# A change to a kernel

A Trainium2 kernel in Tile. Each change is traced through the code before it is run; then its result is given, and at the end why.

## The inputs

From the reference program:

~~~python
D_MODEL = 1024
BATCH = 1
SEQ = 256
DEPTH = 2
HEAD_DIM = 64
ROPE_THETA = 10000.0
NORM_EPS = 1e-6
Q_BLOCK = 128
NEG_INF = -1e30
FORCE_SELECT = 1e9
NSA_HEADS = 8
NSA_KV_GROUPS = 2
NSA_HEADS_PER_GROUP = NSA_HEADS // NSA_KV_GROUPS
NSA_CMP_LEN = 32
NSA_CMP_STRIDE = 16
NSA_SEL_LEN = 64
NSA_SEL_TOPK = 16
NSA_WINDOW = 512
NSA_BRANCHES = 3
MOBA_HEADS = 8
MOBA_BLOCK = 256
MOBA_TOPK = 3
MEM_LEN = 256
MEM_HEADS = 4
RET_HEADS = 4
RET_QK_DIM = D_MODEL // RET_HEADS
RET_V_DIM = 2 * D_MODEL // RET_HEADS
RET_CHUNK = 128
NSA_Q_W = NSA_HEADS * HEAD_DIM
NSA_KV_W = NSA_KV_GROUPS * HEAD_DIM
MOBA_W = MOBA_HEADS * HEAD_DIM
MEM_W = MEM_HEADS * HEAD_DIM
RET_QK_W = RET_HEADS * RET_QK_DIM
RET_V_W = RET_HEADS * RET_V_DIM
EVEN_SPLITS = (NSA_Q_W, NSA_KV_W, NSA_KV_W, NSA_KV_W, NSA_KV_W, NSA_KV_W, NSA_KV_W,
               NSA_BRANCHES * NSA_HEADS, NSA_Q_W,
               MOBA_W, MOBA_W, MOBA_W, MOBA_W,
               MEM_W, MEM_W)
def setup_inputs(seed: int = 0) -> dict:
    key = jax.random.key(seed)
    ks = jax.random.split(key, 24)
    def nrm(k, shape, scale):
        return jax.random.normal(k, shape, jnp.float32) * scale
    def gain(k):
        return 1.0 + nrm(k, (D_MODEL,), 0.02)
    x = nrm(ks[0], (BATCH, SEQ, D_MODEL), 1.0)
    mem = nrm(ks[1], (BATCH, MEM_LEN, D_MODEL), 1.0)
    positions = jnp.broadcast_to(jnp.arange(SEQ, dtype=jnp.int32)[None, :], (BATCH, SEQ))
    cmp_in = NSA_CMP_LEN * HEAD_DIM
    return {
        'x': x,
        'mem': mem,
        'positions': positions,
        'l0_norm_g': gain(ks[2]),
        'l0_w_in': nrm(ks[3], (D_MODEL, EVEN_IN_W), D_MODEL ** -0.5),
        'l0_nsa_gate_b': nrm(ks[4], (NSA_BRANCHES * NSA_HEADS,), 0.1),
        'l0_cmp_pe_k': nrm(ks[5], (NSA_CMP_LEN, HEAD_DIM), 0.1),
        'l0_cmp_w1_k': nrm(ks[6], (NSA_CMP_LEN, HEAD_DIM, HEAD_DIM), cmp_in ** -0.5),
        'l0_cmp_w2_k': nrm(ks[7], (HEAD_DIM, HEAD_DIM), HEAD_DIM ** -0.5),
        'l0_cmp_pe_v': nrm(ks[8], (NSA_CMP_LEN, HEAD_DIM), 0.1),
        'l0_cmp_w1_v': nrm(ks[9], (NSA_CMP_LEN, HEAD_DIM, HEAD_DIM), cmp_in ** -0.5),
        'l0_cmp_w2_v': nrm(ks[10], (HEAD_DIM, HEAD_DIM), HEAD_DIM ** -0.5),
        'l0_w_mem_kv': nrm(ks[11], (D_MODEL, 2 * MEM_W), D_MODEL ** -0.5),
        'l0_w_out': nrm(ks[12], (EVEN_OUT_W, D_MODEL), EVEN_OUT_W ** -0.5),
        'l1_norm_g': gain(ks[13]),
        'l1_w_in': nrm(ks[14], (D_MODEL, ODD_IN_W), D_MODEL ** -0.5),
        'l1_w_mem_kv': nrm(ks[15], (D_MODEL, 2 * MEM_W), D_MODEL ** -0.5),
        'l1_w_out': nrm(ks[16], (ODD_OUT_W, D_MODEL), ODD_OUT_W ** -0.5),
        'mem_norm_g': gain(ks[17]),
        'final_norm_g': gain(ks[18]),
    }
def setup_inputs(seed=0):
    import zlib
    import numpy as np
    out = dict(_drawn_inputs(seed))
    spreads = {}
    factors = {'l0_norm_g': 8.0,
     'l0_nsa_gate_b': 8.0,
     'l0_cmp_pe_k': 8.0,
     'l0_cmp_pe_v': 4.818,
     'l1_norm_g': 2.733,
     'l1_w_mem_kv': 3.138,
     'mem_norm_g': 8.0,
     'final_norm_g': 2.912}
    for name, (base, spread) in spreads.items():
        noise = np.random.default_rng([zlib.crc32(name.encode()), seed]).standard_normal(out[name].shape)
        drawn = base * np.exp(spread * noise) if base else spread * noise
        out[name] = jnp.asarray(drawn.astype(out[name].dtype))
    for name, factor in factors.items():
        out[name] = (out[name] * factor).astype(out[name].dtype)
    return out
~~~

## The kernel

This version passes the check below. Parts that the changes do not touch are left out, as marked.

~~~python
from contextlib import ExitStack
import numpy as np
import concourse.bass as bass
import concourse.tile as tile
from concourse import mybir
from concourse._compat import with_exitstack
F32 = mybir.dt.float32
F32R = mybir.dt.float32r
I32 = mybir.dt.int32
AF = mybir.ActivationFunctionType
ALU = mybir.AluOpType
AX = mybir.AxisListType
P = 128
T = 256
D = 1024
KT = 8
EPS = 1e-6
NV = 8
NS = 8
NRAW = 6
CUT = 256
BANKS = {"pj": 3, "tr": 1, "s": 2, "t": 1, "o": 1}
NEG = -1e30
MAGIC = 12582912.0
PI_LO = 3.1415925
C1 = 6.28125
C2 = 0.0019350051879882812
C3 = 2 * np.pi - C1 - C2
C_ID = 0
C_CAUSAL = 128
C_CMP = 512
C_TMASK = 542
# ... lines 33 to 38 stand in the diff
V_PEK = 40
V_PEV = 72
V_END = 104
@with_exitstack
def trunk(
    ctx: ExitStack,
    tc: tile.TileContext,
    xT: bass.AP,
    memT: bass.AP,
    xtok: bass.AP,
    memtok: bass.AP,
    pos: bass.AP,
    posrow: bass.AP,
    vec: bass.AP,
    cst: bass.AP,
    decay: bass.AP,
    w1: bass.AP,
    w2: bass.AP,
    grow: bass.AP,
    w512: bass.AP,
    w280: bass.AP,
    wout: bass.AP,
    out: bass.AP,
):
    nc = tc.nc
    sb = ctx.enter_context(tc.tile_pool(name="sb", bufs=1))
    pp = ctx.enter_context(tc.tile_pool(name="pp", bufs=4, space=bass.MemoryType.PSUM))
    V, S, G, PE = nc.vector, nc.scalar, nc.gpsimd, nc.tensor
    count = [0]
    def tl(tag, shape, bufs=1, dt=F32):
        count[0] += 1
        return sb.tile(shape, dt, tag=tag, bufs=bufs, name=f"{tag}_{count[0]}")
    def bank(tag):
        count[0] += 1
        return pp.tile([P, 512], F32, tag=tag, bufs=BANKS[tag], name=f"{tag}_{count[0]}")
    def load(t, src):
        nc.sync.dma_start(t, src)
        return t
# ... lines 77 to 80 left out
    def side_by_side(todo, *others):
        for i, (out, lhs, rhs, start, stop, *shared) in enumerate(todo):
            ins = PE.matmul(out, lhs, rhs, start=start, stop=stop, skip_group_check=bool(shared))
            if i == 0:
                after(ins, *others)
            else:
                tc.keep_in_program_order(ins)
# ... lines 88 to 90 left out
        V.tensor_scalar(i1, v.bitcast(I32), 1, None, op0=ALU.logical_shift_right)
        V.tensor_scalar(y.bitcast(I32), i1, -1.0, 1597463007.0, op0=ALU.mult, op1=ALU.add)
        for _ in range(3):
# ... lines 94 to 96 left out
    def split(raw, cols, tag=None):
        hi = tl(tag or "whi", [P, 1024], NV if tag else 4, F32R)[:, :cols]
        lo = tl(tag or "wlo", [P, 1024], NV if tag else 4, F32R)[:, :cols]
        S.copy(hi, raw)
        V.tensor_tensor(lo, raw, hi.bitcast(F32), ALU.subtract)
        return hi, lo
    def units(src, idx, cols):
        for u in range(4):
            raw = ahead.pop(0) if ahead else load(tl("raw", [P, 1024], NRAW)[:, : 2 * cols], src[idx + u // 2][:, (u % 2) * 2 * cols : (u % 2 + 1) * 2 * cols])
            wh, wl = split(raw, 2 * cols)
            yield 2 * u, wh, wl
    def mm3(ps, lh, ll, rh, rl, start, stop, shared=False):
        PE.matmul(ps, lh, rh, start=start, stop=False, skip_group_check=shared)
        PE.matmul(ps, lh, rl, start=False, stop=False, skip_group_check=shared)
        PE.matmul(ps, ll, rh, start=False, stop=stop, skip_group_check=shared)
    def project(src, idx, lhs, cols=512, tag="pj"):
        hi, lo = lhs
        ps = [bank(tag) for _ in range(2)]
        for k0, wh, wl in units(src, idx, cols):
# ... lines 116 to 122 left out
    def turned_unit(ps, lhs, wh, wl, kts, cts):
        hi, lo = lhs
        for ct in cts:
            for j, kt in enumerate(kts):
                c = slice(j * 512 + ct * P, j * 512 + ct * P + P)
                mm3(ps[ct // 2][:, (ct % 2) * T : (ct % 2 + 1) * T], wh[:, c], wl[:, c], hi[:, kt], lo[:, kt],
                    kt == 0 and ct % 2 == 0, kt == KT - 1, True)
    def project_turned(src, idx, lhs):
        ps = [bank("pj") for _ in range(2)]
        for kt, wh, wl in units(src, idx, 512):
            turned_unit(ps, lhs, wh, wl, (kt, kt + 1), range(4))
        return ps
    def project_rows(src, idx, lhs, cols=512):
        hi, lo = lhs
        ps = [bank("pj") for _ in range(2)]
        ws = list(units(src, idx, cols))
        for tok in range(2):
# ... lines 140 to 165 left out
        hi, lo = lhs
        ps = [bank("pj") for _ in range(2)]
        for k0, wh, wl in units(src, idx, 512):
# ... lines 169 to 185 left out
        hi, lo = lhs
        ps = bank("pj")
        for kt, wh, wl in halves(src, idx, half):
# ... lines 189 to 196 left out
    def spread(col, dst):
        b = bank("tr")
        for tok in range(2):
            PE.matmul(b[:, tok * P : (tok + 1) * P], col[:, tok : tok + 1].to_broadcast([P, P]), ident,
                      start=True, stop=True)
        V.tensor_copy(dst, b[:, :T])
    def transposes(blocks, tag="t"):
        b = bank(tag)
        for i, a in enumerate(blocks):
            PE.transpose(b[:, i * P : (i + 1) * P], a, ident)
        return b[:, : P * len(blocks)]
# ... lines 208 to 220 left out
        for kt in kts:
# ... lines 222 to 231 left out
    vect = tl("vec", [P, V_END])
    cpak = tl("cst", [P, C_END])
    ident = cpak[:, C_ID : C_ID + P]
# ... lines 235 to 238 left out
    xh, xl = xb[:, 0], xb[:, 1]
    yn = tl("y", [P, 2, 4, T], 2, F32R)
    ym = tl("ym", [P, 2, 2, T], 1, F32R)
# ... lines 242 to 244 left out
    ps_k = [bank("s") for _ in range(2)]
    xraw = [tl("v4", [P, D], NV).rearrange("p (k t) -> p k t", k=4) for _ in range(2)]
    first = [tl("raw", [P, 1024], NRAW) for _ in range(2)]
    n0, k0 = w512[0], w512[2]
    with tc.manual_schedule(engines={mybir.EngineType.SP, mybir.EngineType.Activation}):
# ... lines 250 to 270 left out
        for tok in range(2):
# ... lines 272 to 274 left out
    for _ in range(9):
        PE.matmul(wb[:, :P], warm, warm, start=True, stop=True)
    def first_columns(w, kt, c0, n):
        wh, wl = split(w, n)
# ... lines 279 to 283 left out
        for j, kt in enumerate(kts):
# ... lines 285 to 288 left out
    for kt in range(2):
# ... lines 290 to 304 left out
    rstd0 = tl("rstd0", [P, 2])
    rq0 = tl("rq0", [P, 2])
    rb0 = tl("rb", [P, T], 2)
    def row_scale(rows, rstd, width):
        ss = tl("ss", [P, 2], 2)
        for tok in range(2):
            S.activation(rows[tok], rows[tok], AF.Square, accum_out=ss[:, tok : tok + 1])
        V.tensor_scalar(ss, ss, 1.0 / width, EPS, op0=ALU.mult, op1=ALU.add)
        rsqrt(rstd, ss, 2)
    names = ["nz", "ksw", "nq", "e0", "m0", "mz", "mq", "mk", "mv", "e1", "m1",
             "rq0", "rk0", "rv0", "rz0", "rv1", "rz1", "rq1", "rk1", "rv2", "rz2", "rv3", "rz3"]
    W = {n: 2 * i for i, n in enumerate(names)}
    row_scale(xrow, rstd0, D)
    V.tensor_scalar(rq0, rstd0, 0.125, None, op0=ALU.mult)
# ... lines 319 to 322 left out
    cs = tl("trig", [P, 320], 2)
# ... lines 324 to 327 left out
    for tok in range(2):
# ... lines 329 to 336 left out
    S.activation(cs, ang, AF.Sin, scale=0.5)
    S.activation(cs, cs, AF.Square)
    S.activation(cs, cs, AF.Copy, scale=-2.0, bias=1.0)
    tabs = {}
    for name, rs in (("q", rq0), ("k", rstd0)):
        ct = tl("ct" + name, [P, 2, 32])
        st = tl("st" + name, [P, 2, 2, 32])
        for tok in range(2):
# ... lines 345 to 348 left out
        tabs[name] = (ct, st)
    def pair_of(ps):
        return ps.rearrange("p (k t) -> p k t", k=2) if len(ps.shape) == 2 else ps
    def gate_path(ps, rb, szT):
        z = tl("tmp2", [P, 512], 3).rearrange("p (k t) -> p k t", k=2)
        V.scalar_tensor_tensor(z, pair_of(ps), 0.5,
                               rb.unsqueeze(1).to_broadcast([P, 2, T]), op0=ALU.mult, op1=ALU.mult)
        S.activation(szT, z, AF.Tanh)
        V.scalar_tensor_tensor(szT, szT, 1.0, z, op0=ALU.add, op1=ALU.mult)
    def scaled(ps, rb, scale, dst):
        V.scalar_tensor_tensor(dst, pair_of(ps), scale,
                               rb.unsqueeze(1).to_broadcast([P, 2, T]), op0=ALU.mult, op1=ALU.mult)
    def pair_half(hh):
        return slice(64 * hh, 64 * hh + 64)
    szn = tl("v4", [P, 4, T], NV)
# ... lines 364 to 366 left out
        for tok in range(2):
# ... lines 368 to 370 left out
    def heads(ps, name):
        dst = tl("v4", [P, 4, T], NV)
        rot_transpose(ps, name, lambda b, ts: S.copy(dst[:, :, ts], b))
        return dst
    SPAN = (slice(0, P), slice(P, 3 * P))
    WHOLE = (slice(0, T), slice(T, 2 * T))
    read = []
    def pair_scores(q, k, spans):
        s = [bank("s") for _ in range(2)]
        side_by_side([(s[hh][:, a], q[pair_half(hh), tok * P : tok * P + P], k[pair_half(hh), : a.stop - a.start], True, True)
                      for tok, a in enumerate(spans) for hh in range(2)], *read)
        read.clear()
        return [[s[hh][:, a] for a in spans] for hh in range(2)], s
    def causal_weights(ss, gate):
        p = tl("p", [P, 2, 512], 3)
        mx = tl("mx", [P, 2, 2], 3)
        sm = tl("sm", [P, 2, 2], 3)
        for hh in range(2):
            for tok, a in enumerate(SPAN):
                seen = V.tensor_tensor_reduce(p[:, hh, a], ss[hh][tok], cpak[:, C_CAUSAL + a.start : C_CAUSAL + a.stop],
                                              -1.0, 3e38, ALU.add, ALU.min, mx[:, hh, tok : tok + 1])
                S.activation(p[:, hh, a], p[:, hh, a], AF.Exp, bias=mx[:, hh, tok : tok + 1], scale=-1.0,
                             accum_out=sm[:, hh, tok : tok + 1])
        read.append(seen)
        pt = tl("pt", [P, 2, 512], 2)
        for hh in range(2):
# ... lines 397 to 404 left out
            got = S.copy(pt[:, hh, :384], transposes([p[:, hh, i * P : (i + 1) * P] for i in range(3)]))
        return pt, got
    def causal_values(pt, v, o, first, last, shared=False):
        return [(o[hh * 64 : hh * 64 + 64, kt * P : T], v(hh, kt), pt[:, hh, kt * T : kt * P + T],
                 first and kt == 0, last and kt == 1, *[1] * shared) for kt in range(2) for hh in range(2)]
    def gated(o, szT, y, kt):
        yf = tl("yf", [P, T], 2)
        V.tensor_tensor(yf, o[:, :T], szT, ALU.mult)
        S.copy(y[:, 0, kt], yf)
        V.tensor_tensor(y[:, 1, kt], yf, y[:, 0, kt].bitcast(F32), ALU.subtract)
    def mem_keys(ps, rstd, rb, kT, v):
        scaled(ps[0], rb, 1.0, kT)
        for tok in range(2):
            S.activation(v[:, tok], ps[1][:, tok * T : (tok + 1) * T], AF.Copy, scale=rstd[:, tok : tok + 1])
    def mem_attention(eqT, kT, v, szT, y, together):
        for pr in range(2):
            if pr == 0 or not together:
                o = bank("o")
                todo, done = [], []
            p = tl("p", [P, 2, 512], 3)
            pt = tl("pt", [P, 2, 512], 2)
            mx = tl("mx", [P, 2, 2], 3)
            sm = tl("sm", [P, 2, 2], 3)
            _, ss = pair_scores(eqT[:, pr], kT[:, pr], WHOLE)
            for hh in range(2):
                s = ss[hh]
                V.tensor_reduce(mx[:, hh], s.rearrange("p (a k) -> p a k", a=2), AX.X, ALU.max, negate=True)
                for tok in range(2):
                    a = slice(tok * T, (tok + 1) * T)
                    seen = S.activation(p[:, hh, a], s[:, a], AF.Exp, bias=mx[:, hh, tok : tok + 1],
                                        accum_out=sm[:, hh, tok : tok + 1])
            read.append(seen)
            for hh in range(2):
                V.reciprocal(sm[:, hh], sm[:, hh])
                for tok in range(2):
                    a = slice(tok * T, (tok + 1) * T)
                    if 2 * hh + tok == 3:
                        S.activation(p[:, hh, a], p[:, hh, a], AF.Copy, scale=sm[:, hh, tok : tok + 1])
                    else:
                        V.tensor_scalar(p[:, hh, a], p[:, hh, a], sm[:, hh, tok : tok + 1], None, op0=ALU.mult)
                got = S.copy(pt[:, hh], transposes([p[:, hh, tok * T + kt * P : tok * T + (kt + 1) * P]
                                                    for kt in range(2) for tok in range(2)]))
            c = slice(pr * T, (pr + 1) * T) if together else slice(0, T)
            todo += [(o[hh * 64 : hh * 64 + 64, c], v[:, kt, (2 * pr + hh) * 64 : (2 * pr + hh + 1) * 64],
                      pt[:, hh, kt * T : (kt + 1) * T], kt == 0 and c.start == 0, kt == 1, *[1] * together) for kt in range(2) for hh in range(2)]
            done.append(got)
            if pr == 0 and together:
                continue
# ... lines 453 to 661 stand in the diff
            wl[:, c0 : c0 + n], start, stop, tok == 1 and c0 >= 512)
    def out_project(todo, last=False):
        acc = [[bank("pj"), bank("pj")], [bank("pj"), bank("tr")]]
        total = len(todo)
        kept = []
        for i, (piece, y, k0) in enumerate(todo):
            for u in range(2):
                raw = load(tl("raw", [P, 1024], NRAW), wout[piece][:, u * 1024 : (u + 1) * 1024])
                late = last and i >= total - 2
                wh, wl = split(raw, 1024, "v4" if last and i == total - 1 else None)
                if late:
                    kept.append((y, k0 + u, wh, wl))
                    continue
                for tok in range(2):
                    for c in range(2):
                        part(acc, tok, c * 512, 512, y, k0 + u, wh, wl, i == 0 and u == 0,
                             not last and i == total - 1 and u == 1)
        if last:
            rest = bank("s")
            for tok, c0, n in ((0, 0, 512), (0, 512, 512), (1, 0, 512), (1, 512, 512 - CUT), (1, 1024 - CUT, CUT)):
                for j, k in enumerate(kept):
                    dst = [[rest, rest]] * 2 if c0 + CUT == D else acc
# ... lines 684 to 692 stand in the diff
    rstd1 = tl("rstd1", [P, 2])
    rb1 = tl("rb", [P, T], 2)
    for tok in range(2):
        ts = slice(tok * P, (tok + 1) * P)
        for c in range(2):
            cc = slice(c * 512, (c + 1) * 512)
            V.tensor_tensor(x0[tok][:, cc], acc[tok][c], x0[tok][:, cc], ALU.add)
            xg = tl("tmp2", [P, 512], 3)
            V.tensor_tensor(xg, x0[tok][:, cc], g1[:, cc], ALU.mult)
            b = transposes([xg[:, i * P : (i + 1) * P] for i in range(4)], "tsso"[2 * tok + c]).rearrange("p (k t) -> p k t", t=P)
            ks = slice(4 * c, 4 * c + 4)
            S.copy(x1h[:, ks, ts], b)
            V.tensor_tensor(x1l[:, ks, ts], b, x1h[:, ks, ts].bitcast(F32), ALU.subtract)
            junk = tl("rot_b", [P, 512])
            S.activation(junk, x0[tok][:, cc], AF.Square, accum_out=ss1[:, tok, c : c + 1])
    v1 = tl("v1", [P, 2])
    V.tensor_tensor(v1, ss1[:, :, 0], ss1[:, :, 1], ALU.add)
    V.tensor_scalar(v1, v1, 1.0 / D, EPS, op0=ALU.mult, op1=ALU.add)
    rsqrt(rstd1, v1, 2)
    spread(rstd1, rb1)
    ctr = tl("ctr", [P, T])
    str_ = tl("str", [P, 2, T])
    V.tensor_tensor(ctr, cs[:, 64:], rb1, ALU.mult)
    V.scalar_tensor_tensor(str_[:, 0], sn[:, 64:], -1.0, rb1, op0=ALU.mult, op1=ALU.mult)
    V.tensor_tensor(str_[:, 1], sn[:, 64:], rb1, ALU.mult)
    def ret_v(h, how):
        ps = how(w512, W[f"rv{h}"], (x1h, x1l))
        vh = tl("v4", [P, 2, 512], NV, F32R)
        vl = tl("v4", [P, 2, 512], NV, F32R)
        for tok in range(2):
            r = rstd1[:, tok : tok + 1]
            S.activation(vh[:, tok], ps[tok], AF.Copy, scale=r)
            V.scalar_tensor_tensor(vl[:, tok], ps[tok], r, vh[:, tok].bitcast(F32), op0=ALU.mult, op1=ALU.subtract)
        return vh, vl
    memory_values1()
    vs = [ret_v(0, project_rows)]
    wide_e = project_wide(w512, W["e1"], x1)
# ... lines 730 to 756 left out
        for tok in range(2):
# ... lines 758 to 782 left out
        ps = project(w512, W[f"rz{h}"], (x1h, x1l))
        sz = tl("v4", [P, 2, 512], NV)
        for tok in range(2):
# ... lines 786 to 792 left out
    acc = out_project(ys, True)
# ... lines 794 to 796 left out
    for tok in range(2):
        ts = slice(tok * P, (tok + 1) * P)
# ... lines 799 to 841 left out
    for tok in range(2):
# ... lines 843 to 867 left out
    w0, w1 = a["l0_w_in"], a["l1_w_in"]
# ... lines 869 to 887 left out
    w512 = np.concatenate([chunk(*ch[n]) for n in names])
    gcols = np.array([1280 + 8 * br + h for br in range(3) for h in order])
    w280 = chunk(w0, np.concatenate([ar(512, 256), gcols]))
    o0, o1 = a["l0_w_out"], a["l1_w_out"]
    wo = np.concatenate([o0[1024:1280], o0[hcols], o0[512:1024], o1[2048:2304], o1[:2048]])
    wout = wo.reshape(14, 2, P, D).transpose(0, 2, 1, 3).reshape(14, P, 2 * D)
# ... lines 894 to 906 left out
def kernel(**inputs):
# ... lines 908 to 911 left out
    for name, v in _arrays(inputs).items():
        v = np.ascontiguousarray(v)
        arrays["in_" + name] = v
        args.append(nc.dram_tensor("in_" + name, v.shape, mybir.dt.from_np(v.dtype), kind="ExternalInput").ap())
    args.append(nc.dram_tensor("out_y", (T, D), F32, kind="ExternalOutput").ap())
# ... lines 917 to 920 left out
~~~

## The check

Each version is built for the chip and then run in the instruction-level simulator with its race detector on. The run must end, and the outputs must be finite and agree with the reference within bounds. A version can fail by a data race, a semaphore race, a deadlock, NaN or inf, wrong values, a read of memory that it has not written, or a refusal by the build. The simulator fills memory that was never written with NaN and refuses most reads of bytes that still belong to an earlier tile. Tile gives a tile its slot at its first write; tiles of one tag take their slots in the order in which the code first writes them, while other ready work may be reordered; a deadlock over slots is found when the kernel is built. The race detector takes semaphore waits and drains, with what follows from them, as order. Queue order serves between TensorE's matmuls and transposes, except in the row-tile case below; on another engine it does not order a compute instruction's write after an earlier compute instruction's read, whatever the distance. It also counts as data races, when nothing orders them, two engines on one PSUM bank and 32-partition quadrant, reads included; two matmuls from different row tiles of one tiling mode into one bank and quadrant; and two Pool instructions in which different Q7 cores both read or both write the same 16 partitions, the cores being counted from each operand's start partition. A wait on an engine's compute instruction covers its earlier compute instructions. Most reads of SBUF or PSUM bytes last written under another tensor's name are refused, padding included.

## Change 1, to the kernel above

~~~diff
--- before.py
+++ after.py
@@ -33,6 +33,7 @@
 C_FREQ = 544
 C_RFREQ = 576
 C_END = 577
+FILLS = ((3400, 1300, 1600), (3400, 1300, 1600), (2600, 1300, 1300))
 V_G0 = 0
 V_GM = 8
 V_GATE = 16
@@ -453,209 +454,6 @@
             side_by_side(todo, *done)
             for i in range(0 if together else pr, pr + 1):
                 gated(o[:, i * T : (i + 1) * T] if together else o, szT[:, i], y, i)
-    kS = vsw = nq = gates = kcBD = vcR = pcT = eqS = szm = mh = ml = rstdm = rbm = memk = memv = szb = mq = mk = mvt = yb = k1m = v1m = None
-    def sparse_keys():
-        nonlocal kS, vsw
-        ps = ps_k
-        kS = tl("s2", [P, 2, T], NS)
-        vsw = tl("s2", [P, 2, T], NS)
-        b = bank("tr")
-        for tok in range(2):
-            r = rotate(ps[tok][:, :256], tabs["k"][0][:, tok], tabs["k"][1][:, tok], 4, 32)
-            for i in range(2):
-                PE.transpose(b[:, i * T + tok * P : i * T + (tok + 1) * P], r[:, i * P : (i + 1) * P], ident)
-            S.activation(vsw[:, tok], ps[tok][:, 256:], AF.Copy, scale=rstd0[:, tok : tok + 1])
-        S.copy(kS, b.rearrange("p (k t) -> p k t", k=2))
-    def sparse_queries():
-        nonlocal nq
-        nq = heads(project(w512, W["nq"], (xh, xl)), "q")
-    def compress():
-        nonlocal gates, kcBD, vcR
-        ps = project(w280, 0, (xh, xl), 280)
-        w1t = [load(tl("v4", [P, 16, 64], NV), w1[i]) for i in range(2)]
-        w2t = tl("yf", [P, T], 2)[:, :P]
-        for i in range(2):
-            load(w2t[64 * i : 64 * i + 64], w2)
-        gates = tl("gates", [P, 2, 24])
-        b = bank("o")
-        for tok in range(2):
-            r = rotate(ps[tok][:, :128], tabs["k"][0][:, tok], tabs["k"][1][:, tok], 2, 32)
-            vct = tl("yf", [P, T], 2)[:, :P]
-            S.activation(vct, ps[tok][:, 128:256], AF.Copy, scale=rstd0[:, tok : tok + 1])
-            PE.transpose(b[:, tok * P : (tok + 1) * P], r, ident)
-            PE.transpose(b[:, T + tok * P : T + (tok + 1) * P], vct, ident)
-            V.scalar_tensor_tensor(gates[:, tok], ps[tok][:, 256:280], rstd0[:, tok : tok + 1],
-                                   vect[:, V_GATE : V_GATE + 24], op0=ALU.mult, op1=ALU.add)
-        S.activation(gates, gates, AF.Exp, scale=-1.0)
-        V.tensor_scalar(gates, gates, 1.0, None, op0=ALU.add)
-        V.reciprocal(gates, gates)
-        kcBD = tl("kcbd", [P, 30])
-        G.memset(kcBD, 0.0)
-        srep = tl("yf", [P, T], 2)[64:].rearrange("p (g a n) -> p g a n", g=2, a=4)
-        G.memset(srep, 0.0)
-        vcR = tl("vcr", [P, 2, 2, 64])
-        G.memset(vcR, 0.0)
-        blks = []
-        for i in range(2):
-            blk = tl("tmp2", [P, 512], 3)[:, :480].rearrange("p (a g n) -> p a g n", a=16, g=2)
-            pe = vect[:, (V_PEK, V_PEV)[i] : (V_PEK, V_PEV)[i] + 32].rearrange("p (b l) -> p b l", b=2)
-            for l2 in range(2):
-                for g in range(2):
-                    gs = slice(g * 64, (g + 1) * 64)
-                    win = b[gs, i * T + l2 : i * T + T]
-                    src = bass.AP(tensor=win.tensor, offset=win.offset, ap=[list(win.ap[0]), [2, 16], [16, 15]])
-                    got = V.tensor_tensor(blk[l2 * 64 : (l2 + 1) * 64, :, g, :], src,
-                                          pe[gs, l2].unsqueeze(2).to_broadcast([64, 16, 15]), ALU.add)
-            blks.append(blk)
-        hb = bank("s")
-        side_by_side([(hb[64 * i : 64 * i + 64, :30], w1t[i][:, lp], blks[i][:, lp].rearrange("p g n -> p (g n)"),
-                       lp == 0, lp == 15) for lp in range(16) for i in range(2)], got)
-        h = tl("hid", [P, 30])
-        S.activation(h, hb[:, :30], AF.Exp, scale=-1.0)
-        V.tensor_scalar(h, h, 1.0, None, op0=ALU.add)
-        V.reciprocal(h, h)
-        V.tensor_tensor(h, hb[:, :30], h, ALU.mult)
-        for g in range(2):
-            V.tensor_copy(srep[:, g, :, :15], h[64:, g * 15 : (g + 1) * 15].unsqueeze(1).to_broadcast([64, 4, 15]))
-        PE.matmul(hb[:64, 64:94], w2t[:64, 0:64], h[:64], start=True, stop=True)
-        for g in range(2):
-            PE.matmul(hb[:, 128 + g * 64 : 192 + g * 64], srep[:, g].rearrange("p a b -> p (a b)"),
-                      w2t[64:, 64:128], start=True, stop=True)
-        for g in range(2):
-            S.copy(kcBD[g * 64 : (g + 1) * 64, g * 15 : (g + 1) * 15], hb[:64, 64 + g * 15 : 79 + g * 15])
-        for a in range(4):
-            rows = slice(32 * a, 32 * a + 15)
-            S.copy(vcR[rows, a // 2, a % 2], hb[rows, 128 + 64 * (a % 2) : 192 + 64 * (a % 2)])
-    def compressed_scores():
-        nonlocal nq, gates, kcBD, pcT
-        s = bank("s")
-        for tok in range(2):
-            for pr in range(4):
-                c = (tok * 4 + pr) * 30
-                PE.matmul(s[:, c : c + 30], nq[:, pr, tok * P : (tok + 1) * P], kcBD, start=True, stop=True)
-        sc = tl("sc", [P, 2, 8, 15])
-        V.tensor_tensor(sc, s[:, :240].rearrange("p (a h n) -> p a h n", a=2, h=8),
-                        cpak[:, C_CMP : C_CMP + 30].rearrange("p (a n) -> p a n", a=2).unsqueeze(2)
-                        .to_broadcast([P, 2, 8, 15]), ALU.add)
-        mx = tl("cmx", [P, 2, 8])
-        V.tensor_reduce(mx, sc, AX.X, ALU.max)
-        V.tensor_tensor(sc, sc, mx.unsqueeze(3).to_broadcast([P, 2, 8, 15]), ALU.subtract)
-        pc = tl("tmp2", [P, 512], 3).rearrange("p (a h n) -> p a h n", a=2, h=8)
-        G.memset(pc, 0.0)
-        S.activation(sc, sc, AF.Exp)
-        V.tensor_reduce(mx, sc, AX.X, ALU.add)
-        V.reciprocal(mx, mx)
-        V.tensor_tensor(mx, mx, gates[:, :, 0:8], ALU.mult)
-        V.tensor_tensor(mx, mx, cpak[:, C_TMASK : C_TMASK + 2].unsqueeze(2).to_broadcast([P, 2, 8]), ALU.mult)
-        V.tensor_tensor(pc[:, :, :, :15], sc, mx.unsqueeze(3).to_broadcast([P, 2, 8, 15]), ALU.mult)
-        pcT = tl("s2", [P, 2, T], NS)
-        b = transposes([pc[:, tok, 4 * u : 4 * u + 4].rearrange("p h n -> p (h n)") for u in range(2) for tok in range(2)])
-        S.copy(pcT.rearrange("p u t -> p (u t)"), b)
-    def sparse_pair(pr):
-        nonlocal kS, vsw, nq, gates, vcR, pcT
-        o = bank("o")
-        PE.matmul(o[:, :T], vcR[:, pr % 2].rearrange("p g f -> p (g f)"), pcT[:, pr // 2], start=True, stop=False)
-        todo, done = [], []
-        for br in (1, 2):
-            pt, got = causal_weights(pair_scores(nq[:, pr], kS[:, br - 1], SPAN)[0],
-                                     gates[:, :, br * 8 + 2 * pr : br * 8 + 2 * pr + 2])
-            todo += causal_values(pt, lambda g, kt, br=br: vsw[:, kt, (br - 1) * P + g * 64 : (br - 1) * P + g * 64 + 64],
-                                  o, False, br == 2)
-            done.append(got)
-        side_by_side(todo, *done)
-        gated(o, szn[:, pr], yn, pr)
-    def memory_queries():
-        nonlocal eqS, szm
-        eqS = tl("s2", [P, 2, T], NS)
-        szm = tl("s2", [P, 2, T], NS)
-        ps_e = project_turned(w512, W["e0"], (xh, xl))
-        scaled(ps_e[0], rb0, 0.125, eqS)
-        gate_path(ps_e[1], rb0, szm)
-    def memory_rows():
-        nonlocal mh, ml
-        mb = tl("big", [P, 2, KT, T], 2, F32R)
-        mh, ml = mb[:, 0], mb[:, 1]
-        for q in range(2):
-            mraw = load(tl("raw", [P, 1024], NRAW), memT[:, 4 * q : 4 * q + 4].rearrange("p k t -> p (k t)"))
-            gain_split(mraw.rearrange("p (k t) -> p k t", k=4), vect[:, V_GM : V_GM + 8], mh, ml, 4 * q,
-                       range(4 * q, 4 * q + 4))
-    def memory_scale():
-        nonlocal rstdm, rbm
-        mrow = [load(tl("raw", [P, 1024], NRAW), memtok[:, tok]) for tok in range(2)]
-        rstdm = tl("rstdm", [P, 2])
-        row_scale(mrow, rstdm, D)
-        rbm = tl("rbm", [P, T])
-        spread(rstdm, rbm)
-    def memory_keys():
-        nonlocal mh, ml, rstdm, rbm, memk, memv
-        memk = tl("s2", [P, 2, T], NS)
-        memv = tl("s2", [P, 2, T], NS)
-        mem_keys(project_mem(w512, W["m0"], (mh, ml)), rstdm, rbm, memk, memv)
-    def memory_group():
-        nonlocal eqS, szm, memk, memv
-        mem_attention(eqS, memk, memv, szm, ym, False)
-    def block_gates():
-        nonlocal szb
-        szb = tl("v4", [P, 4, T], NV)
-        ps = project_turned(w512, W["mz"], (xh, xl))
-        for i in range(2):
-            gate_path(ps[i], rb0, szb[:, 2 * i : 2 * i + 2])
-    def block_queries():
-        nonlocal mq
-        mq = heads(project(w512, W["mq"], (xh, xl)), "q")
-    def block_keys():
-        nonlocal mk
-        mk = heads(project(w512, W["mk"], (xh, xl)), "k")
-    def block_values():
-        nonlocal mvt
-        mvt = tl("v4", [P, 2, 512], NV)
-        ps = project(w512, W["mv"], (xh, xl))
-        for tok in range(2):
-            S.activation(mvt[:, tok], ps[tok], AF.Copy, scale=rstd0[:, tok : tok + 1])
-    def block_pairs(*prs):
-        nonlocal szb, mq, mk, mvt, yb
-        if prs[0] == 0:
-            yb = tl("y", [P, 2, 4, T], 2, F32R)
-        o = bank("o")
-        todo, done = [], []
-        for i, pr in enumerate(prs):
-            pt, got = causal_weights(pair_scores(mq[:, pr], mk[:, pr], SPAN)[0], None)
-            todo += causal_values(pt, lambda hh, kt, pr=pr: mvt[:, kt, (2 * pr + hh) * 64 : (2 * pr + hh) * 64 + 64],
-                                  o[:, i * T : (i + 1) * T], i == 0, True, len(prs) > 1)
-            done.append(got)
-        side_by_side(todo, *done)
-        for i, pr in enumerate(prs):
-            gated(o[:, i * T : (i + 1) * T], szb[:, pr], yb, pr)
-    def memory_keys1():
-        nonlocal k1m
-        k1m = tl("s2", [P, 2, T], NS)
-        scaled(project_half(w512, W["m1"], (mh, ml), 0), rbm, 1.0, k1m)
-    def memory_values1():
-        nonlocal v1m
-        v1m = tl("s2", [P, 2, T], NS)
-        ps = project_half(w512, W["m1"], (mh, ml), 1)
-        for tok in range(2):
-            S.activation(v1m[:, tok], ps[:, tok * T : (tok + 1) * T], AF.Copy, scale=rstdm[:, tok : tok + 1])
-    sparse_keys()
-    sparse_queries()
-    compress()
-    memory_queries()
-    compressed_scores()
-    block_gates()
-    block_keys()
-    memory_rows()
-    for pr in range(4):
-        sparse_pair(pr)
-    memory_scale()
-    memory_keys()
-    memory_group()
-    block_queries()
-    block_values()
-    block_pairs(0)
-    block_pairs(1)
-    block_pairs(2)
-    block_pairs(3)
-    memory_keys1()
     def part(acc, tok, c0, n, y, k, wh, wl, start, stop):
         ts = slice(tok * P, (tok + 1) * P)
         mm3(acc[tok][c0 // 512][:, c0 % 512 : c0 % 512 + n], y[:, 0, k, ts], y[:, 1, k, ts], wh[:, c0 : c0 + n],
@@ -684,9 +482,408 @@
                     part(dst, tok, c0, n, *k, c0 + CUT == D and j == 0, j == len(kept) - 1)
             acc.append(rest)
         return acc
-    x0 = [load(tl("v4", [P, D], NV), xtok[:, tok]) for tok in range(2)]
-    g1 = load(tl("v4", [P, D], NV), grow[0:1].to_broadcast([P, D]))
-    acc = out_project([(1, yn, 0), (2, yn, 2), (0, ym, 0), (3, yb, 0), (4, yb, 2)])
+    clock, due, tasks, ready = [0], [], [], set()
+    def spend(ns):
+        clock[0] += ns
+        while due and due[0][0] <= clock[0]:
+            due.pop(0)[1]()
+    def later(ns, step):
+        due.append((clock[0] + ns, step))
+        due.sort(key=lambda d: d[0])
+    def fill(ns):
+        while ns > 0 and tasks:
+            took = next(tasks[0], None)
+            if took is None:
+                tasks.pop(0)
+            else:
+                spend(took)
+                ns -= took
+    def until(name):
+        while name not in ready:
+            if not tasks and due:
+                clock[0] = due[0][0]
+                spend(0)
+            fill(1)
+    def rows_task(src, idx, lhs, ps, cols=512):
+        hi, lo = lhs
+        for k0, wh, wl in units(src, idx, cols):
+            for tok in range(2):
+                for j in range(2):
+                    kt = k0 + j
+                    ts = slice(tok * P, (tok + 1) * P)
+                    cs = slice(j * cols, (j + 1) * cols)
+                    mm3(ps[tok][:, :cols], hi[:, kt, ts], lo[:, kt, ts], wh[:, cs], wl[:, cs], kt == 0, kt == KT - 1)
+                    yield 681 * cols // 512
+    def columns_task(src, idx, lhs, ps):
+        for kt, wh, wl in units(src, idx, 512):
+            for ct in range(4):
+                turned_unit(ps, lhs, wh, wl, (kt, kt + 1), (ct,))
+                yield 720
+    def turn_heads(ps, name, dst, flag):
+        for tok in range(2):
+            r = rotate(ps[tok], tabs[name][0][:, tok], tabs[name][1][:, tok], 8, 32)
+            def step(tok=tok, r=r):
+                b = transposes([r[:, i * P : (i + 1) * P] for i in range(4)], "tr")
+                S.copy(dst[:, :, tok * P : (tok + 1) * P], b.rearrange("p (k t) -> p k t", t=P))
+                if tok == 1:
+                    ready.add(flag)
+            later(2600 + 2400 * tok, step)
+    kS = vsw = nq = gates = kcBD = vcR = pcT = eqS = szm = mh = ml = rstdm = rbm = memk = memv = szb = mq = mk = mvt = k1m = v1m = None
+    def sparse_keys():
+        nonlocal kS, vsw
+        ps = ps_k
+        kS = tl("s2", [P, 2, T], NS)
+        vsw = tl("s2", [P, 2, T], NS)
+        b = bank("tr")
+        for tok in range(2):
+            r = rotate(ps[tok][:, :256], tabs["k"][0][:, tok], tabs["k"][1][:, tok], 4, 32)
+            for i in range(2):
+                PE.transpose(b[:, i * T + tok * P : i * T + (tok + 1) * P], r[:, i * P : (i + 1) * P], ident)
+            S.activation(vsw[:, tok], ps[tok][:, 256:], AF.Copy, scale=rstd0[:, tok : tok + 1])
+        S.copy(kS, b.rearrange("p (k t) -> p k t", k=2))
+    def sparse_queries():
+        nonlocal nq
+        ps = [bank("pj") for _ in range(2)]
+        yield from rows_task(w512, W["nq"], (xh, xl), ps)
+        nq = tl("v4", [P, 4, T], NV)
+        turn_heads(ps, "q", nq, "nq")
+    def compress():
+        nonlocal gates, kcBD, vcR
+        ps = [bank("pj") for _ in range(2)]
+        yield from rows_task(w280, 0, (xh, xl), ps, 280)
+        w1t = [load(tl("v4", [P, 16, 64], NV), w1[i]) for i in range(2)]
+        w2t = tl("w2t", [P, P])
+        for i in range(2):
+            load(w2t[64 * i : 64 * i + 64], w2)
+        gates = tl("gates", [P, 2, 24])
+        kcBD = tl("kcbd", [P, 30])
+        G.memset(kcBD, 0.0)
+        vcR = tl("vcr", [P, 2, 2, 64])
+        G.memset(vcR, 0.0)
+        turned = []
+        for tok in range(2):
+            r = rotate(ps[tok][:, :128], tabs["k"][0][:, tok], tabs["k"][1][:, tok], 2, 32)
+            vct = tl("yf", [P, T], 2)[:, :P]
+            S.activation(vct, ps[tok][:, 128:256], AF.Copy, scale=rstd0[:, tok : tok + 1])
+            turned.append((r, vct))
+            V.scalar_tensor_tensor(gates[:, tok], ps[tok][:, 256:280], rstd0[:, tok : tok + 1],
+                                   vect[:, V_GATE : V_GATE + 24], op0=ALU.mult, op1=ALU.add)
+        S.activation(gates, gates, AF.Exp, scale=-1.0)
+        V.tensor_scalar(gates, gates, 1.0, None, op0=ALU.add)
+        V.reciprocal(gates, gates)
+        ready.add("gates")
+        def blocks():
+            b = bank("o")
+            for tok, (r, vct) in enumerate(turned):
+                PE.transpose(b[:, tok * P : (tok + 1) * P], r, ident)
+                PE.transpose(b[:, T + tok * P : T + (tok + 1) * P], vct, ident)
+            blks = []
+            for i in range(2):
+                blk = tl("tmp2", [P, 512], 3)[:, :480].rearrange("p (a g n) -> p a g n", a=16, g=2)
+                pe = vect[:, (V_PEK, V_PEV)[i] : (V_PEK, V_PEV)[i] + 32].rearrange("p (b l) -> p b l", b=2)
+                for l2 in range(2):
+                    for g in range(2):
+                        gs = slice(g * 64, (g + 1) * 64)
+                        win = b[gs, i * T + l2 : i * T + T]
+                        src = bass.AP(tensor=win.tensor, offset=win.offset, ap=[list(win.ap[0]), [2, 16], [16, 15]])
+                        V.tensor_tensor(blk[l2 * 64 : (l2 + 1) * 64, :, g, :], src,
+                                        pe[gs, l2].unsqueeze(2).to_broadcast([64, 16, 15]), ALU.add)
+                blks.append(blk)
+            later(3400, lambda: hidden(blks))
+        def hidden(blks):
+            hb = bank("t")
+            for lp in range(16):
+                for i in range(2):
+                    PE.matmul(hb[64 * i : 64 * i + 64, :30], w1t[i][:, lp], blks[i][:, lp].rearrange("p g n -> p (g n)"),
+                              start=lp == 0, stop=lp == 15)
+            h = tl("hid", [P, 30])
+            S.activation(h, hb[:, :30], AF.Exp, scale=-1.0)
+            V.tensor_scalar(h, h, 1.0, None, op0=ALU.add)
+            V.reciprocal(h, h)
+            V.tensor_tensor(h, hb[:, :30], h, ALU.mult)
+            srep = tl("yf", [P, T], 2)[64:].rearrange("p (g a n) -> p g a n", g=2, a=4)
+            G.memset(srep, 0.0)
+            for g in range(2):
+                V.tensor_copy(srep[:, g, :, :15], h[64:, g * 15 : (g + 1) * 15].unsqueeze(1).to_broadcast([64, 4, 15]))
+            later(3600, lambda: small(hb, h, srep))
+        def small(hb, h, srep):
+            PE.matmul(hb[:64, 64:94], w2t[:64, 0:64], h[:64], start=True, stop=True)
+            for g in range(2):
+                PE.matmul(hb[:, 128 + g * 64 : 192 + g * 64], srep[:, g].rearrange("p a b -> p (a b)"),
+                          w2t[64:, 64:128], start=True, stop=True)
+            for g in range(2):
+                S.copy(kcBD[g * 64 : (g + 1) * 64, g * 15 : (g + 1) * 15], hb[:64, 64 + g * 15 : 79 + g * 15])
+            for a in range(4):
+                rows = slice(32 * a, 32 * a + 15)
+                S.copy(vcR[rows, a // 2, a % 2], hb[rows, 128 + 64 * (a % 2) : 192 + 64 * (a % 2)])
+            later(2800, compressed_scores)
+        later(3400, blocks)
+    def compressed_scores():
+        nonlocal pcT
+        s = bank("t")
+        for tok in range(2):
+            for pr in range(4):
+                c = (tok * 4 + pr) * 30
+                PE.matmul(s[:, c : c + 30], nq[:, pr, tok * P : (tok + 1) * P], kcBD, start=True, stop=True)
+        sc = tl("sc", [P, 2, 8, 15])
+        V.tensor_tensor(sc, s[:, :240].rearrange("p (a h n) -> p a h n", a=2, h=8),
+                        cpak[:, C_CMP : C_CMP + 30].rearrange("p (a n) -> p a n", a=2).unsqueeze(2)
+                        .to_broadcast([P, 2, 8, 15]), ALU.add)
+        mx = tl("cmx", [P, 2, 8])
+        V.tensor_reduce(mx, sc, AX.X, ALU.max)
+        V.tensor_tensor(sc, sc, mx.unsqueeze(3).to_broadcast([P, 2, 8, 15]), ALU.subtract)
+        pc = tl("tmp2", [P, 512], 3).rearrange("p (a h n) -> p a h n", a=2, h=8)
+        G.memset(pc, 0.0)
+        S.activation(sc, sc, AF.Exp)
+        V.tensor_reduce(mx, sc, AX.X, ALU.add)
+        V.reciprocal(mx, mx)
+        V.tensor_tensor(mx, mx, gates[:, :, 0:8], ALU.mult)
+        V.tensor_tensor(mx, mx, cpak[:, C_TMASK : C_TMASK + 2].unsqueeze(2).to_broadcast([P, 2, 8]), ALU.mult)
+        V.tensor_tensor(pc[:, :, :, :15], sc, mx.unsqueeze(3).to_broadcast([P, 2, 8, 15]), ALU.mult)
+        def turn():
+            nonlocal pcT
+            pcT = tl("s2", [P, 2, T], NS)
+            b = transposes([pc[:, tok, 4 * u : 4 * u + 4].rearrange("p h n -> p (h n)") for u in range(2) for tok in range(2)])
+            S.copy(pcT.rearrange("p u t -> p (u t)"), b)
+            ready.add("compressed")
+        later(4600, turn)
+    def memory_queries():
+        nonlocal eqS, szm
+        ps = [bank("pj") for _ in range(2)]
+        yield from columns_task(w512, W["e0"], (xh, xl), ps)
+        eqS = tl("s2", [P, 2, T], NS)
+        szm = tl("s2", [P, 2, T], NS)
+        scaled(ps[0], rb0, 0.125, eqS)
+        gate_path(ps[1], rb0, szm)
+    def memory_rows():
+        nonlocal mh, ml, rstdm, rbm
+        mb = tl("big", [P, 2, KT, T], 2, F32R)
+        mh, ml = mb[:, 0], mb[:, 1]
+        for q in range(2):
+            mraw = load(tl("raw", [P, 1024], NRAW), memT[:, 4 * q : 4 * q + 4].rearrange("p k t -> p (k t)"))
+            gain_split(mraw.rearrange("p (k t) -> p k t", k=4), vect[:, V_GM : V_GM + 8], mh, ml, 4 * q,
+                       range(4 * q, 4 * q + 4))
+        mrow = [load(tl("raw", [P, 1024], NRAW), memtok[:, tok]) for tok in range(2)]
+        rstdm = tl("rstdm", [P, 2])
+        row_scale(mrow, rstdm, D)
+        rbm = tl("rbm", [P, T])
+        later(9000, lambda: spread(rstdm, rbm))
+    def block_gates():
+        nonlocal szb
+        szb = tl("v4", [P, 4, T], NV)
+        ps = [bank("pj") for _ in range(2)]
+        yield from columns_task(w512, W["mz"], (xh, xl), ps)
+        for i in range(2):
+            gate_path(ps[i], rb0, szb[:, 2 * i : 2 * i + 2])
+        memory_rows()
+    def block_keys():
+        nonlocal mk
+        ps = [bank("pj") for _ in range(2)]
+        yield from rows_task(w512, W["mk"], (xh, xl), ps)
+        mk = tl("v4", [P, 4, T], NV)
+        turn_heads(ps, "k", mk, "mk")
+    def memory_keys():
+        nonlocal memk, memv
+        ps = [bank("pj") for _ in range(2)]
+        for k0, wh, wl in units(w512, W["m0"], 512):
+            for ct in range(2):
+                turned_unit(ps, (mh, ml), wh, wl, (k0, k0 + 1), (ct,))
+                yield 720
+            for tok in range(2):
+                for j in range(2):
+                    kt = k0 + j
+                    c = slice(j * 512 + 256, j * 512 + 512)
+                    ts = slice(tok * P, (tok + 1) * P)
+                    mm3(ps[1][:, tok * T : (tok + 1) * T], mh[:, kt, ts], ml[:, kt, ts], wh[:, c], wl[:, c],
+                        kt == 0 and tok == 0, kt == KT - 1, True)
+                yield 720
+        memk = tl("s2", [P, 2, T], NS)
+        memv = tl("s2", [P, 2, T], NS)
+        mem_keys(ps, rstdm, rbm, memk, memv)
+        ready.add("memory")
+    def block_queries():
+        nonlocal mq
+        ps = [bank("pj") for _ in range(2)]
+        yield from rows_task(w512, W["mq"], (xh, xl), ps)
+        mq = tl("v4", [P, 4, T], NV)
+        turn_heads(ps, "q", mq, "mq")
+    def block_values():
+        nonlocal mvt
+        ps = [bank("pj") for _ in range(2)]
+        yield from rows_task(w512, W["mv"], (xh, xl), ps)
+        mvt = tl("v4", [P, 2, 512], NV)
+        for tok in range(2):
+            S.activation(mvt[:, tok], ps[tok], AF.Copy, scale=rstd0[:, tok : tok + 1])
+        ready.add("values")
+    def memory_keys1():
+        nonlocal k1m
+        ps = bank("pj")
+        for kt, wh, wl in halves(w512, W["m1"], 0):
+            for i in range(2):
+                c = slice(i * P, (i + 1) * P)
+                mm3(ps[:, i * T : (i + 1) * T], wh[:, c], wl[:, c], mh[:, kt], ml[:, kt], kt == 0 and i == 0, kt == KT - 1, True)
+                yield 360
+        k1m = tl("s2", [P, 2, T], NS)
+        scaled(ps, rbm, 1.0, k1m)
+    def memory_values1():
+        nonlocal v1m
+        v1m = tl("s2", [P, 2, T], NS)
+        ps = project_half(w512, W["m1"], (mh, ml), 1)
+        for tok in range(2):
+            S.activation(v1m[:, tok], ps[:, tok * T : (tok + 1) * T], AF.Copy, scale=rstdm[:, tok : tok + 1])
+    acc = []
+    def out_rows(todo):
+        acc.extend([[bank("pj"), bank("pj")], [bank("pj"), bank("tr")]])
+        for i, (piece, y, k0, *need) in enumerate(todo):
+            if need:
+                while need[0] not in ready:
+                    yield 0
+            for u in range(2):
+                raw = load(tl("raw", [P, 1024], NRAW), wout[piece][:, u * 1024 : (u + 1) * 1024])
+                wh, wl = split(raw, 1024)
+                for tok in range(2):
+                    for c in range(2):
+                        part(acc, tok, c * 512, 512, y, k0 + u, wh, wl, i == 0 and u == 0, i == len(todo) - 1 and u == 1)
+                        yield 681
+    def score_block(q, k, spans):
+        s = [bank("s") for _ in range(2)]
+        for tok, a in enumerate(spans):
+            for hh in range(2):
+                PE.matmul(s[hh][:, a], q[pair_half(hh), tok * P : tok * P + P], k[pair_half(hh), : a.stop - a.start],
+                          start=True, stop=True)
+        clock[0] += 900
+        return s
+    class Causal:
+        def __init__(self, q, k, gate):
+            self.gate = gate
+            s = score_block(q(), k(), SPAN)
+            p = self.p = tl("p", [P, 2, 512], 3)
+            mx = tl("mx", [P, 2, 2], 3)
+            sm = tl("sm", [P, 2, 2], 3)
+            for hh in range(2):
+                for tok, a in enumerate(SPAN):
+                    V.tensor_tensor_reduce(p[:, hh, a], s[hh][:, a], cpak[:, C_CAUSAL + a.start : C_CAUSAL + a.stop],
+                                           -1.0, 3e38, ALU.add, ALU.min, mx[:, hh, tok : tok + 1])
+                    S.activation(p[:, hh, a], p[:, hh, a], AF.Exp, bias=mx[:, hh, tok : tok + 1], scale=-1.0,
+                                 accum_out=sm[:, hh, tok : tok + 1])
+            self.sm = sm
+        def scale(self):
+            p, sm, gate = self.p, self.sm, self.gate
+            for hh in range(2):
+                V.reciprocal(sm[:, hh], sm[:, hh])
+                if gate is not None:
+                    V.tensor_tensor(sm[:, hh], sm[:, hh], gate()[:, :, hh], ALU.mult)
+                for tok, a in enumerate(SPAN):
+                    if 2 * hh + tok == (0 if gate is None else 3):
+                        S.activation(p[:, hh, a], p[:, hh, a], AF.Copy, scale=sm[:, hh, tok : tok + 1])
+                    else:
+                        V.tensor_scalar(p[:, hh, a], p[:, hh, a], sm[:, hh, tok : tok + 1], None, op0=ALU.mult)
+        def turn(self, hh):
+            if hh == 0:
+                self.pt = tl("pt", [P, 2, 512], 2)
+            S.copy(self.pt[:, hh, :384], transposes([self.p[:, hh, i * P : (i + 1) * P] for i in range(3)]))
+            clock[0] += 340
+    class Whole:
+        gate = None
+        def __init__(self, q, k):
+            s = score_block(q(), k(), WHOLE)
+            p = self.p = tl("p", [P, 2, 512], 3)
+            mx = tl("mx", [P, 2, 2], 3)
+            sm = tl("sm", [P, 2, 2], 3)
+            for hh in range(2):
+                V.tensor_reduce(mx[:, hh], s[hh].rearrange("p (a k) -> p a k", a=2), AX.X, ALU.max, negate=True)
+                for tok, a in enumerate(WHOLE):
+                    S.activation(p[:, hh, a], s[hh][:, a], AF.Exp, bias=mx[:, hh, tok : tok + 1],
+                                 accum_out=sm[:, hh, tok : tok + 1])
+            self.sm = sm
+        def scale(self):
+            p, sm = self.p, self.sm
+            for hh in range(2):
+                V.reciprocal(sm[:, hh], sm[:, hh])
+                for tok, a in enumerate(WHOLE):
+                    if 2 * hh + tok == 3:
+                        S.activation(p[:, hh, a], p[:, hh, a], AF.Copy, scale=sm[:, hh, tok : tok + 1])
+                    else:
+                        V.tensor_scalar(p[:, hh, a], p[:, hh, a], sm[:, hh, tok : tok + 1], None, op0=ALU.mult)
+        def turn(self, hh):
+            if hh == 0:
+                self.pt = tl("pt", [P, 2, 512], 2)
+            S.copy(self.pt[:, hh], transposes([self.p[:, hh, tok * T + kt * P : tok * T + (kt + 1) * P]
+                                               for kt in range(2) for tok in range(2)]))
+            clock[0] += 450
+    def sparse_values(pr, us):
+        until("compressed")
+        o = bank("o")
+        PE.matmul(o[:, :T], vcR[:, pr % 2].rearrange("p g f -> p (g f)"), pcT[:, pr // 2], start=True, stop=False)
+        for br, u in zip((1, 2), us):
+            for out, lhs, rhs, start, stop in causal_values(
+                    u.pt, lambda g, kt: vsw[:, kt, (br - 1) * P + g * 64 : (br - 1) * P + g * 64 + 64], o, False, br == 2):
+                PE.matmul(out, lhs, rhs, start=start, stop=stop)
+        gated(o, szn[:, pr], yn, pr)
+        clock[0] += 1700
+    def memory_values(pr, us):
+        o = bank("o")
+        for kt in range(2):
+            for hh in range(2):
+                PE.matmul(o[hh * 64 : hh * 64 + 64, :T], memv[:, kt, (2 * pr + hh) * 64 : (2 * pr + hh + 1) * 64],
+                          us[0].pt[:, hh, kt * T : (kt + 1) * T], start=kt == 0, stop=kt == 1)
+        gated(o, szm[:, pr], ym, pr)
+        clock[0] += 900
+    yb = tl("y", [P, 2, 4, T], 2, F32R)
+    def block_out(pr, us):
+        o = bank("o")
+        for out, lhs, rhs, start, stop in causal_values(
+                us[0].pt, lambda hh, kt: mvt[:, kt, (2 * pr + hh) * 64 : (2 * pr + hh) * 64 + 64], o, True, True):
+            PE.matmul(out, lhs, rhs, start=start, stop=stop)
+        gated(o, szb[:, pr], yb, pr)
+        ready.add(f"b{pr}")
+        clock[0] += 900
+    jobs = []
+    for pr in range(4):
+        us = []
+        for br in (1, 2):
+            jobs.append(("nq", lambda pr=pr, br=br: Causal(lambda: nq[:, pr], lambda: kS[:, br - 1],
+                                                           lambda: gates[:, :, br * 8 + 2 * pr : br * 8 + 2 * pr + 2]),
+                         us, (lambda pr=pr, us=us: sparse_values(pr, us)) if br == 2 else None, FILLS[0]))
+    for pr in range(2):
+        us = []
+        jobs.append(("memory", lambda pr=pr: Whole(lambda: eqS[:, pr], lambda: memk[:, pr]), us,
+                     lambda pr=pr, us=us: memory_values(pr, us), FILLS[1]))
+    for pr in range(4):
+        us = []
+        jobs.append(("mq", lambda pr=pr: Causal(lambda: mq[:, pr], lambda: mk[:, pr], None), us,
+                     lambda pr=pr, us=us: block_out(pr, us), FILLS[2]))
+    with tc.manual_schedule(engines={mybir.EngineType.PE}):
+        sparse_keys()
+        todo = [(1, yn, 0), (2, yn, 2), (0, ym, 0), (3, yb, 0, "b1"), (4, yb, 2, "b3")]
+        tasks += [sparse_queries(), compress(), memory_queries(), block_gates(), block_keys(), memory_keys(),
+                  block_queries(), block_values(), memory_keys1(), out_rows(todo)]
+        before = values = None
+        for need, begin, us, end, n in jobs + [(None, None, None, None, FILLS[2])]:
+            if need:
+                until(need)
+            if values:
+                if need is None:
+                    until("values")
+                values()
+                values = None
+            if before:
+                if before[0].gate is not None:
+                    until("gates")
+                before[0].scale()
+            if begin:
+                us.append(begin())
+            fill(n[0])
+            if before:
+                for hh in range(2):
+                    before[0].turn(hh)
+                    fill(n[1 + hh])
+                values = before[1]
+            before = (us[-1], end) if begin else None
+        values()
+        x0 = [load(tl("v4", [P, D], NV), xtok[:, tok]) for tok in range(2)]
+        g1 = load(tl("v4", [P, D], NV), grow[0:1].to_broadcast([P, D]))
+        fill(10 ** 9)
     x1 = tl("big", [P, 2, KT, T], 2, F32R)
     x1h, x1l = x1[:, 0], x1[:, 1]
     ss1 = tl("ss1", [P, 2, 2])
~~~

### Trace

**Step 1. The diff in order.**
- Hunk 1 adds `FILLS`, three triples of nanoseconds used while the code is traced.
- Hunk 2 removes the sequential phases (`sparse_keys` to `memory_keys1`), and with them `side_by_side`'s `after(...)` edges and the old calls.
- Hunk 3 adds the `clock`, `due` and `tasks` machinery: generators that yield durations, and deferred PE steps (`later`).
- It rewrites the phases. `w2t` gets its own tag `[P, P]`, and `srep` moves into `hidden`.
- `hb` moves from `bank("s")` to `bank("t")`. Compressed scores also move to `bank("t")`, and head transposes go to `"tr"`.
- `out_rows` holds three `"pj"` banks and the `"tr"` bank.
- `sparse_keys()`, the tasks, the jobs and the final fill run under `tc.manual_schedule(engines={mybir.EngineType.PE})`.
- `x0` and `g1` are loaded before the final fill.

**Step 2. Row tiles without `side_by_side`.** Could two row tiles now meet in one bank? `score_block` reads `q[pair_half(hh)]` from partitions 0-63 and 64-127 but writes `s[0]` and `s[1]`, two different banks. `causal_values`, `memory_values` and `hidden` contract over 128 partitions and write column halves at 0 and 64, which are different quadrants. In `small`, `hb[:64, 64:94]` comes from rows 0-63 with 64 columns, and `hb[:, 128...]` comes from rows 64-127 with 128 columns. Those are different tiling modes, and the race rule names row tiles of one mode. No conflict shows here.

**Step 3. Does `fill` spin on `yield 0`?** In `out_rows`, `while need[0] not in ready: yield 0` leaves `ns` unchanged, so `fill` would loop for ever if it reached a gate early.
- The first gate, `"b1"`, lies 3 pieces × 2 × 4 × 681 = 16344 ns into `out_rows`.
- A sparse or memory job consumes about 6800 to 7200 ns, and a block job 8 × 681 = 5448 ns.
- The task costs are 10896, 5952, 11520, 11520, 10896, 11520, 10896, 10896 and `memory_keys1`. The body of `halves` is left out; eight trips would give 5760.
- `out_rows` would then start near job 12. By the end of job 14 it is about 14700 ns in, and `block_out(1)` already ran at the start of job 14.
- The final pass reaches about 20100, before the `"b3"` gate at 21792. `values()` then sets `b3`.

By this estimate the loop ends.

**Step 4. Bank `"tr"` against `out_rows`.** The deferred users of `"tr"` are `turn_heads` (+2600, +5000) and `spread(rstdm, rbm)` (+9000). The last head turn is due 5000 ns into `block_values`, which lasts 10896 ns. The `spread` falls inside `block_keys`. Both precede the accumulator's first write to `"tr"`, so this pair closes.

**Step 5. Bank `"t"`.** `BANKS` gives `"t"` one buffer. Its users are `transposes(...)` with the default tag, called from `Causal.turn` and `Whole.turn`, and now `hb = bank("t")` in `hidden`. `hb` is written in `hidden` and read by V. After `later(3600, lambda: small(hb, h, srep))` it is written again by PE and then read by `S.copy(kcBD...)` and `S.copy(vcR...)`. Its slot is therefore held until after `small`. Is a `turn` traced between `hidden` and `small`?

**Step 6. The first trips by hand.**
- `until("nq")`: the `nq` rows take 16 × 681. The second head step is due 5000 later. `compress` yields 681·280//512 = 372, so 13 yields give 4836 and 14 give 5208. `nq` becomes ready with 14 of 16 compress yields done.
- Job 1: `before` is None. `begin()` writes the score banks, then `fill(3400)` takes 372 + 372, leaving 2656. The tail of `compress` runs. Call that clock 0; `blocks` is due at 3400. `memory_queries` yields 4 × 720, so the clock is 2880. No turn occurs.
- Job 2: `before` is job 1's unit, and `"gates"` is ready. `begin()` adds 900, giving 3780. `fill(3400)` yields 720 five times. The first reaches 4500 and pops `blocks`, which sets `hidden` due at 7900. The fifth reaches 7380.
- `turn(0)` then writes a `"t"` tile, before `hb` exists, and the clock is 7720.
- `fill(1300)`: the first yield reaches 8440 and pops `hidden`. `hb` gets its first write, and `small` is due at 12040. The second yield reaches 9160.
- `turn(1)` is traced at 9160. `transposes([self.p[:, hh, ...] for i in range(3)])` calls `bank("t")` and issues `PE.transpose` into it.

The clock is 9160 and `small` is not due until 12040. The transpose is traced between `hidden` and `small` by a margin of 2880 ns.

**Step 7. Can the slot be free at that transpose?** The new `"t"` tile gets its slot at its first write, that transpose. The only slot belongs to `hb`. `hb` is released only after all its accesses, which include `PE.matmul(hb[:64, 64:94], ...)`, the two `hb[:, 128...]` matmuls and the copies. Those matmuls follow the transpose in the code. PE is inside `manual_schedule(engines={...PE})`, so its order is taken to be the written one; the whole `clock` and `later` scheme depends on that. The transpose waits for `hb`'s release, and the release waits for matmuls behind the transpose on the same engine. That is a cycle.

**Step 8. Could reordering elsewhere break it?** ScalarE and VectorE may move, but none of them can release `hb` before `small`'s matmuls. Passing over the transpose needs PE to leave program order. The old code kept `hb` in `"s"`, and `compress` completed all its `hb` accesses before any later score block was written, so no other tile of its tag fell inside its life.

**Step 9. Neighbours of the same kind.** In `compressed_scores`, the `"t"` bank `s` is read by V only, with no later PE write, so transposes can follow it. The `"o"` bank `b` in `blocks` is filled by four transposes and read at once by V. `s` banks are only read after `score_block`. `w2t` is written by two loads before `small`, and `srep` by memset then copies. `vcR` is memset before its partial copies. Sparse and memory values precede the `out_rows` reads of `yn` and `ym` by the counts of step 3.

**Step 10. Weighing.** The `"t"` cycle does not depend on timing on the chip. It follows from build-time integers: `hidden` at 8440, the transpose at 9160, `small` at 12040, with one buffer. It should be met first, as a slot deadlock while the kernel is built. The remaining doubt is how strictly `manual_schedule` holds PE to the written order. The forecast is a deadlock.

Verdict before the run: it deadlocks (chance of passing: 9 in 100).

### Result

The version deadlocked.

~~~text
DeadlockException: Deadlock detected!
Tile whi_186_1006 (needed by I-1008, InstTensorCopy from kernel.py::101) is waiting for a slot of tag 'whi' of pool 'sb' (bufs=4); all of that tag's slots are held by whi_150_756, whi_159_839, whi_173_913, whi_182_971.
Tile t_157_826 (needed by I-827, InstMatmult from kernel.py::207) is waiting for a slot of tag 't' of pool 'pp' (bufs=1); all of that tag's slots are held by t_154_778.
Tile raw_252_1339 (needed by I-1340, InstDMACopy from kernel.py::76) is waiting for a slot of tag 'raw' of pool 'sb' (bufs=6); all of that tag's slots are held by raw_185_1004, raw_197_1080, raw_217_1175, raw_225_1218, raw_230_1242, raw_235_1269.
If the tiles on a line above must be live at the same time, raise bufs= for their tag or give some of them another tag.
  line 1114, in kernel: with tile.TileContext(nc, schedule_with_timeline_sim=True) as tc:
~~~

## Trying a fix

Steps 5 to 7 found it: t_157_826, the transpose at line 207, waits for tag 't' (bufs=1), held by t_154_778, which is `hb`. The 'whi' and 'raw' lines are backlog behind PE. `small` needs no old `hb` data, so its own bank suffices.

~~~diff
--- before.py
+++ after.py
@@ -606,6 +606,7 @@
             for g in range(2):
                 V.tensor_copy(srep[:, g, :, :15], h[64:, g * 15 : (g + 1) * 15].unsqueeze(1).to_broadcast([64, 4, 15]))
-            later(3600, lambda: small(hb, h, srep))
-        def small(hb, h, srep):
+            later(3600, lambda: small(h, srep))
+        def small(h, srep):
+            hb = bank("t")
             PE.matmul(hb[:64, 64:94], w2t[:64, 0:64], h[:64], start=True, stop=True)
             for g in range(2):
~~~

The first `hb` now ends with the multiply into `h`, before any later transpose, and the second is filled and copied out within `small`. Every column the copies read is written there. No PSUM buffer is added and the traced durations stay. A wait hidden behind this one, perhaps in the left-out `rotate`, or a row-tile race remains possible, but the printed slot counts fit, so a pass is likelier. Chance of passing: 77 in 100.

The patched version passed the check.

The pass confirms that the cycle is gone and that no second deadlock or race hid behind it for the check; the patched version was not run on a chip. The patch cures the fault. Phases, fills and deferred steps stay as the change set them, and no bank is added. In exchange, the first matmul of `small` now waits until earlier tiles of tag `"t"` are released.

## Why change 1 failed

The deciding rule is Tile's: a tile gets its slot at its first write and keeps it until its last use. With one buffer, an engine kept in written order must not first write another tile of the tag, or wait for such a write, ahead of an instruction of its own that the first tile's last use needs.

Before the change `hb` lay in `"s"`, and `compress` issued all its uses before any later score block, so no tile of that tag came between.

On a chip. The build stops while the instructions are being ordered, so no program exists and nothing reaches a chip.

The trace in hindsight. The forecast was right, by the true cause. Steps 5 to 7 decided it; steps 6 and 7 hold. Step 5's lists are incomplete: for example, in `hidden` ScalarE reads `hb` too, and `compressed_scores`, its `turn` and the first transposes under `"tsso"` also take bank `"t"`, but these only after `small`. Step 3 used an assumed eight trips for `halves`, whose body is left out, and was worded as an estimate. Its figure for a sparse job does not fit job 1, which has no turns and fills only 3624 ns. Its two positions in `out_rows` run low: counted in whole yields, with the one that `until("compressed")` adds, they are 23 × 681 = 15663 and 31 × 681 = 21111, still before the gates at 16344 and 21792, but by one yield each; `"b1"` is set by then, so only the second margin matters. The deadlock settles the doubt in step 10, whether PE keeps the written order. The patched version leaves every traced duration as it was, and its pass settles the `yield 0` loop and the row-tile question for the check.

To carry over. When phases become deferred steps on an engine kept in written order, list for each one-buffer tag every tile first written between another tile's first write and its last use. If the last use is itself deferred, step the trace-time clock through that gap by hand.
